# A change to a kernel

A Trainium2 kernel in raw Bass. Each change is traced through the code before it is run; then its result is given, and at the end why.

## The inputs

From the reference program:

~~~python
D_MODEL = 1024
BATCH = 1
SEQ = 256
DEPTH = 2
CTX_LEN = 256
GRID_W = 64
MLA_HEADS = 8
QK_NOPE_DIM = 64
QK_ROPE_DIM = 32
QK_HEAD_DIM = QK_NOPE_DIM + QK_ROPE_DIM
V_HEAD_DIM = 64
Q_LORA_RANK = 256
KV_LORA_RANK = 128
MLA_OUT = MLA_HEADS * V_HEAD_DIM
CONV_DIM = 512
CONV_K = 3
IN_SPLITS = [Q_LORA_RANK,
             Q_LORA_RANK + KV_LORA_RANK,
             Q_LORA_RANK + KV_LORA_RANK + QK_ROPE_DIM,
             Q_LORA_RANK + KV_LORA_RANK + QK_ROPE_DIM + CONV_DIM,
             Q_LORA_RANK + KV_LORA_RANK + QK_ROPE_DIM + 2 * CONV_DIM]
D_IN = Q_LORA_RANK + KV_LORA_RANK + QK_ROPE_DIM + 3 * CONV_DIM
KV_COL_START = Q_LORA_RANK
KV_COL_END = Q_LORA_RANK + KV_LORA_RANK + QK_ROPE_DIM
MIX_WIDTH = MLA_OUT + CONV_DIM
D_FF = 2816
N_MOD = 9
ROPE_BASE = 10000.0
EPS = 1e-6
Q_BLOCK = 128
ATTN_SCALE = 1.0 / math.sqrt(QK_HEAD_DIM)
HEAD_DIM = 64
ROPE_THETA = 10000.0
NEG_INF = -1e30
NA_HEADS = 8
NA_WIN_H = 8
NA_WIN_W = 16
DIFF_HEADS = 4
SWA_BLOCK = 128
def setup_inputs(seed=0):
    out = dict(first_inputs(seed))
    for name, value in second_inputs(seed + 1).items():
        if name != "x":
            out[name + "_2"] = value
    return out
def setup_inputs(seed=0):
    import zlib
    import numpy as np
    out = dict(_drawn_inputs(seed))
    spreads = {}
    factors = {'ctx': 3.274,
     'b_ada': 2.979,
     'q_norm_w': 8.0,
     'kv_norm_w': 8.0,
     'norm1_g_2': 5.319,
     'norm2_g_2': 4.097,
     'na_rpb_2': 8.0,
     'diff_lambda_2': 4.436,
     'diff_subln_g_2': 4.998,
     'swa_sink_2': 8.0}
    for name, (base, spread) in spreads.items():
        noise = np.random.default_rng([zlib.crc32(name.encode()), seed]).standard_normal(out[name].shape)
        drawn = base * np.exp(spread * noise) if base else spread * noise
        out[name] = __import__('jax').numpy.asarray(drawn.astype(out[name].dtype))
    for name, factor in factors.items():
        out[name] = (out[name] * factor).astype(out[name].dtype)
    return out
~~~

## The kernel

This version passes the check below. Parts that the changes do not touch are left out, as marked.

~~~python
from contextlib import ExitStack
from functools import lru_cache
import concourse.bass as bass
import numpy as np
from concourse import mybir
F32 = mybir.dt.float32
F32R = mybir.dt.float32r
U32 = mybir.dt.uint32
BF16 = mybir.dt.bfloat16
ALU = mybir.AluOpType
ACT = mybir.ActivationFunctionType
AX = mybir.AxisListType.X
P = 128
D = 1024
KC = D // P
TL, TC = 256, 256
T = TL + TC
LAT, CTX = slice(0, TL), slice(TL, T)
# ... lines 19 to 23 left out
QK, NOPE, ROPE, VD = 96, 64, 32, 64
# ... lines 25 to 38 left out
HD = 64
# ... lines 40 to 42 left out
PH, NKEYS, TOPK = 8, 128, 16
# ... lines 44 to 53 left out
SUB = 8
BLOCK = 16
GROUP = 8
UP_BANKS = (0, 1, 6)
KEY_BANK, TURN_BANK = 2, 7
OUT_BANKS = 6
X_BANKS = ((0, 1), (6, 7))
WORK = 22016
# ... lines 62 to 80 left out
ORDER = {0: (3, 2, 0, 1), 1: (0, 1)}
PICKED = 3
DENSE = {0: 3 * P, 1: TL}
# ... lines 84 to 88 left out
def routing_units(l):
    tile, between, blocks = (16, 2, DENSE[0] // BLOCK) if l == 0 else (28, 4, DENSE[1] // BLOCK)
    first = tile * len(ORDER[l])
    tiles = [range(j * tile, j * tile + tile) for j in range(len(ORDER[l]))]
    gates = [range(first + b * between, first + b * between + between) for b in range(blocks)]
    return tiles, gates, range(first + blocks * between, NKEYS)
# ... lines 95 to 97 left out
def routing_panels(l):
    tiles, gates, rest = routing_units(l)
# ... lines 100 to 115 left out
def picked_places():
    tiles, gates, rest = routing_units(0)
# ... lines 118 to 121 left out
def picked_unit(place):
    kind, k, c = place
    tiles, gates, rest = routing_units(0)
# ... lines 125 to 145 left out
    before = [k for k in range(q) if row_buffer(k) == row_buffer(q)]
# ... lines 147 to 149 left out
    before = row_before(q)[0]
# ... lines 151 to 156 left out
def split_beside(l):
    tiles, gates, rest = routing_units(l)
    return [units[-1] for units in gates] if l == 1 else list(rest[1:-2:2])
# ... lines 160 to 167 left out
    before = 0 if l == 0 else NKEYS - len(split_beside(0))
# ... lines 169 to 176 left out
class Plan:
    def __init__(self):
# ... lines 179 to 203 left out
        for l, name in ((0, "even"), (1, "odd")):
# ... lines 205 to 215 left out
            for j in range(len(tiles)):
                self.key_unit[l, j] = self.use(name, f"peer_keys_{l}", 0, UNIT, 16 + keys[j] + 3)
                first = 0 if j == 0 else tiles[j - 1][keys_at(l, j - 1)] // 2
# ... lines 219 to 248 left out
class Steps:
    def __init__(self, eng, sem):
        self.eng, self.sem, self.n = eng, sem, 0
# ... lines 252 to 256 left out
    def link(self, ins):
        self.count(ins)
        self.wait()
def first_places():
    at, out = 0, []
    for first, last, width in PAIR_BLOCKS:
# ... lines 263 to 268 left out
def spread(ap, axis, n):
    ap = ap.unsqueeze(axis)
    return ap.to_broadcast([n if i == axis else s for i, s in enumerate(ap.shape)])
def build(nc, d, out_dram, stop=None):
    plan = Plan()
    lay, n_params = param_layout()
    with ExitStack() as ctx:
        sb = lambda name, shape: ctx.enter_context(nc.sbuf_tensor(name, shape, F32))
        sem = lambda name: ctx.enter_context(nc.semaphore(name))
# ... lines 278 to 280 left out
        def high_low(name, shape, at, floats=0):
            return nc.alloc_sbuf_tensor_at(name, shape, F32R, offset=at + 4 * floats)
# ... lines 283 to 285 left out
        work, work_at = placed("work", [P, WORK])
        ring_low = high_low("weight_ring_low", [P, SLOTS, UNIT], ring_at)
        h_low = high_low("h_low", [P, KC, T], h_at)
# ... lines 289 to 300 left out
        ps = [ctx.enter_context(nc.psum_tensor(f"bank{b}", [P, 512], F32)) for b in range(BANKS)]
        gates_dram = nc.dram_tensor("gates", [T // BLOCK, P, NKEYS * BLOCK], F32, kind="Internal").ap()
# ... lines 303 to 310 left out
        def scratch():
            at = [0]
            def take(*shape):
                n = int(np.prod(shape))
                v = work[:, at[0]:at[0] + n]
                at[0] += n
                assert at[0] <= WORK, at[0]
# ... lines 318 to 323 left out
        turn_iota = ps[TURN_BANK][:, 3 * P:]
# ... lines 325 to 361 left out
        context_copied, values_copied = sem("context_copied"), sem("values_copied")
        lora_ready, conv_input, conv_ready = sem("lora_ready"), sem("conv_input"), sem("conv_ready")
        scores_done, max_ready, exp_done = sem("scores_done"), sem("max_ready"), sem("exp_done")
        probs_turned, turned_copied = sem("probs_turned"), sem("turned_copied")
        probs_joined = sem("probs_joined")
        outs_done, rows_ready = sem("outs_done"), sem("rows_ready")
        inverses_ready, pairs_scaled = sem("inverses_ready"), sem("pairs_scaled")
        inverses_turned, inverses_copied = sem("inverses_turned"), sem("inverses_copied")
# ... lines 370 to 376 stand in the diff
        gelu_ready = sem("gelu_ready")
        gelu_stored = [sem(f"gelu_stored{b}") for b in range(2)]
        gelu_loaded = [sem(f"gelu_loaded{b}") for b in range(4)]
        gate_spread, gate_copied, x_turned, final_loaded = sem("gate_spread"), sem("gate_copied"), sem("x_turned"), sem("final_loaded")
        final_added, final_weighted, final_squared, final_bias = (sem(f"final_{n}") for n in ("added", "weighted", "squared", "bias"))
        final_rooted, final_inverted, first_scaled, second_scaled = (sem(n) for n in ("final_rooted", "final_inverted", "first_scaled", "second_scaled"))
        out_stored = sem("out_stored")
        stages = []
# ... lines 385 to 421 left out
        h_high = high_low("h_high", [P, KC, T], work_at, high_at)
        in_high = high_low("in_high", [P, 2, UNIT], work_at, high_at + KC * T)
        assert high_at + KC * T + 2 * UNIT <= WORK
        ffn_low = high_low("ffn_low", [P, FC, T], work_at)
        ffn_high_first = high_low("ffn_high", [P, FC - 1, T], work_at, FC * T)
        out_high = high_low("out_high", [P, 2, FH * P], h_at)
        ffn_high_last = high_low("ffn_high_last", [P, T], h_at, 2 * FH * P)
        assert (2 * FC - 1) * T <= WORK and 2 * FH * P + T <= KC * T
        out_first = high_low("out_first", [P, FH * P], work_at, high_at + KC * T)
# ... lines 431 to 441 left out
        mixer_w_high = high_low("mixer_w_high", [P, 2, UNIT], work_at, 2 * T)
        assert 2 * T + 2 * UNIT <= shared_at
        mla_q, mla_k = take(HEADS, T), take(HEADS, T)
        mix_h_high = high_low("mix_h_high", [P, KC, T], work_at, shared_at)
        mix_w_high = high_low("mix_w_high", [P, 2, UNIT], work_at, shared_at + KC * T)
# ... lines 447 to 461 left out
        proj_wide = high_low("proj_wide", [P, 2, D], work_at, WORK - 2 * D)
        proj_more = high_low("proj_more", [P, 2, D], work_at, gb_at + CC * T)
        assert gb_at + 2 * CC * T + T == WORK - 2 * D
# ... lines 465 to 467 left out
        parts_high["even"] = high_low("parts_even", [P, KC, T], work_at, shared_at + 12 * T)
        proj_even = high_low("proj_even", [P, 2, D], work_at, shared_at + 20 * T)
        even_high_at = shared_at + 12 * 4 * T // 2
        even_h_high = high_low("even_h_high", [P, KC, T], work_at, even_high_at)
        assert even_high_at + KC * T <= WORK
# ... lines 473 to 479 left out
        odd_h_high = high_low("odd_h_high", [P, KC, T], work_at, odd_high_at)
        assert odd_high_at + KC * T + 4 * D <= WORK
        parts_high["odd"] = odd_h_high
        proj_odd = high_low("proj_odd", [P, 4, D], work_at, odd_high_at + KC * T)
# ... lines 484 to 515 left out
        cand, cand2 = (work[:, pick_at2 + k * PH * SUMS:pick_at2 + (k + 1) * PH * SUMS].rearrange("p (h n) -> p h n", h=PH) for k in range(2))
        same = nc.alloc_sbuf_tensor_at("same", [P, PH, TOPK, TOPK], BF16, offset=work_at + 4 * pick_at2)
        keyed = nc.alloc_sbuf_tensor_at("keyed", [P, PH, TOPK, TOPK], BF16, offset=work_at + 4 * pick_at2 + 2 * PH * TOPK * TOPK)
        places = nc.alloc_sbuf_tensor_at("places", [P, 2, PH, TOPK], BF16, offset=work_at + 4 * (pick_at2 + HP * NKEYS))
# ... lines 520 to 524 left out
        soft, soft_sum, soft_inv = take(PH, TOPK), take(PH), take(PH)
        routed = take(3, T)
        peer_high_at = 15744
        gelu_at = peer_high_at + KC * T
        gelu_parts = {l: work[:, gelu_at:gelu_at + 4 * t].rearrange("p (a b t) -> p a b t", a=2, b=2) for l, t in ((0, DENSE[0]), (1, T))}
        assert gelu_at + 4 * T <= WORK
        peer_h_high = high_low("peer_h_high", [P, KC, T], work_at, peer_high_at)
        query_w_high = high_low("query_w_high", [P, 2, UNIT], work_at, down_at)
# ... lines 533 to 538 stand in the diff
        take = scratch()
        gate_rest = take(2, T // BLOCK, GROUP, BLOCK)
        gelu_nears = {1: take(2, 2, T)}
        gelu_far = h[:, 0:4, :].rearrange("p (a b) t -> p a b t", a=2)
        gates_size = DENSE[0] * GROUP
        gate_part = lambda at: work[:, at:at + gates_size].rearrange("p (b f k) -> p b f k", b=DENSE[0] // BLOCK, f=GROUP)
        gate_first = gate_part(0), gate_part(HP * T)
        near_at = gates_size
        gelu_nears[0] = work[:, near_at:near_at + 4 * DENSE[0]].rearrange("p (a b t) -> p a b t", a=2, b=2)
        first_low_at = near_at + 4 * DENSE[0]
        row0 = HP * T - HP * P - D
        assert first_low_at + DENSE[0] <= row0
        down_ats = {0: HP * T + gates_size, 1: down_at}
        down_highs = {l: high_low(f"down_high_{l}", [P, 2, 2, D], work_at, down_ats[l]) for l in range(2)}
        assert down_at + 4 * D <= peer_high_at
        hidden_high = high_low("hidden_high", [P, 2, 2, T], work_at, peer_high_at)
        hidden_low = high_low("hidden_low", [P, 2, 2, T], work_at, peer_high_at + 4 * T)
        first_hidden = high_low("first_hidden", [P, 4, TL], work_at, down_at + 4 * D)
        first_high = high_low("first_high", [P, DENSE[0]], work_at, down_ats[0] + 4 * D)
        first_low = high_low("first_low", [P, DENSE[0]], work_at, first_low_at)
        assert down_at + 4 * D + 4 * TL <= peer_high_at and down_ats[0] + 4 * D + DENSE[0] <= peer_high_at
        def hidden_parts(l, m, k):
# ... lines 561 to 564 left out
            return hidden_high[:, m % 2, k, 0:DENSE[l]], hidden_low[:, m % 2, k, 0:DENSE[l]]
        third_high = dict(
            ffn=high_low("third_ffn", [P, UNIT], work_at, (FC - 4) * T), mix=high_low("third_mix", [P, UNIT], work_at, shared_at + 2 * HEADS * T),
            even=high_low("third_even", [P, UNIT], work_at, shared_at + 8 * T), odd=high_low("third_odd", [P, UNIT], work_at, odd_high_at + KC * T),
            pee=high_low("third_peer", [P, UNIT], work_at, gelu_at))
        assert UNIT == 4 * T and gelu_at + UNIT <= WORK
        def gates_in(l, g):
            return gate_first[g % 2] if l == 0 else gate_rest[:, g % 2, 0:DENSE[1] // BLOCK]
        sum_rows, out_rows = (work[:, 2 * T + k * 2 * D:2 * T + (k + 1) * 2 * D].rearrange("p (a b) -> p a b", a=2) for k in range(2))
# ... lines 574 to 577 left out
        picked_h = work[:, peer_high_at:peer_high_at + KC * T].rearrange("p (k t) -> p k t", k=KC)[:, :, picked_tokens]
        picked_sum = h[:, :, picked_tokens]
        pick_at = gelu_at + 4 * DENSE[0]
        picked_acts, pick_gates, pick_at_f = (work[:, pick_at + k * P:pick_at + k * P + P] for k in range(3))
        pick_index = work[:, pick_at + 3 * P:pick_at + 4 * P].bitcast(U32)
        assert pick_at + 4 * P <= WORK
        def picked_row(q):
            b = row_buffer(q)
            if b == 2 * ROW_BUFFERS:
                return work[:, row0 - D:row0]
            if b > 2 * ROW_BUFFERS:
                late = HP * T + (b - 2 * ROW_BUFFERS - 1) * D
                return work[:, late:late + D]
            row = work[:, row0 + b * D:row0 + b * D + D] if b < ROW_BUFFERS else params[:, (b - ROW_BUFFERS) * D:(b - ROW_BUFFERS + 1) * D]
            return row
        assert lay["bias"] == (0, ROW_BUFFERS * D)
        def gelu_in(l, m, k):
            return (gelu_nears[l] if m % 4 < 2 else gelu_far)[:, m % 2, k, 0:DENSE[l]]
        def head_half(ap, n, c, cols):
            return ap[64 * n:64 * n + 64, c, cols]
        def high_of(name):
            return dict(ffn=(h_high, in_high), mix=(mix_h_high, mix_w_high), even=(even_h_high, mixer_w_high),
                        odd=(odd_h_high, mixer_w_high), pee=(peer_h_high, query_w_high))["even" if name == "even" else name[:3]]
# ... lines 601 to 606 left out
        def weight_unit(name, s, k):
            if name[:3] == "ffn":
                return plan.in_unit[name][k]
            first = dict(mix="in_{}", even="even_in", odd="odd_in", peer="peer_q_{}")[name.split("_")[0]]
# ... lines 611 to 742 left out
        def _(sp):
            first = lay["ident"][0]
            sp.dma_start(params[:, first:], d["params"][:, first:]).then_inc(params_loaded, 16)
            sp.dma_start(x[:, :, LAT], d["x"]).then_inc(x_loaded, 16)
# ... lines 747 to 756 left out
            def peer_loads(name, l, t):
                nt, b0, t0, p0 = t // P, at[name]["peer"], at[name]["ptile"], plan.panel0[name]
                t = DENSE[l]
                e0, blocks, stored0 = b0 * NKEYS, t // BLOCK, b0 * DENSE[0] // BLOCK
                gates, up = routing_units(l)[1], routing_panels(l)[2]
# ... lines 762 to 768 left out
                def load_gelu(m):
                    sp.wait_ge(gelu_stored[m % 2], 16 * (b0 * PAIRS // 2 + m // 2 + 1))
                    dst = gelu_nears[l] if m % 4 < 2 else gelu_far
                    sp.dma_start(dst[:, m % 2, :, 0:t], gelu_dram[m, :, :, 0:t]).then_inc(gelu_loaded[m % 4], 16)
                def load_gates(g, half):
                    part = slice(half * blocks // 2, (half + 1) * blocks // 2)
                    src = gates_dram[part, :, g * GROUP * BLOCK:(g + 1) * GROUP * BLOCK].rearrange("b s k -> s b k")
                    sp.dma_start(gates_in(l, g)[:, part].rearrange("p b f k -> p b (f k)"), src).then_inc(gates_loaded[g % 2], 16)
# ... lines 777 to 781 left out
                for u in range(plan.up_unit[l, 0] + SLOTS, down0 + SLOTS):
# ... lines 783 to 787 left out
                    if u - SLOTS in pair_of:
# ... lines 789 to 795 left out
                        for half in range(2):
                            if kept == blocks and j == gates_kept + half + (1 if l == 1 else 2):
                                for b in range(2):
                                    sp.wait_ge(gates_stored[b], 16 * (stored0 + (blocks if l == 0 or half else blocks // 2)) // 2)
# ... lines 800 to 824 left out
            while u < len(plan.loads) and plan.loads[u][0] in names:
                name = plan.loads[u][0]
                if u == plan.in_unit["ffn1_0"][2]:
                    sp.dma_start(params[:, 0:first], d["params"][:, 0:first]).then_inc(tables_loaded, 16)
# ... lines 829 to 855 left out
        def _(pe):
            mm = nc.tensor.matmul
# ... lines 858 to 1012 left out
            def out_product(name, t):
                b0, order, high = at[name]["parts"], parts_order(name), parts_high[name]
                p0, j0 = at[name]["pooled"], at[name]["pooled_proj"]
                def proj_ready(dc):
                    if dc < pooled_proj(name):
                        pe.wait_ge(proj_pooled, j0 + dc + 1)
                    else:
                        pe.wait_ge(proj_split, b0 - j0 + dc - pooled_proj(name) + 1)
                late = len(parts_of(name)[0][max(parts_of(name)[0])])
                def product(dc, places):
                    slot = proj_unit(name, dc) % SLOTS
                    for k in places:
# ... lines 1025 to 1027 left out
                        elif dc == 0 or k >= KC - late:
                            pe.wait_ge(parts_split, b0 - p0 + k - len(pooled_parts(name)) + 1)
# ... lines 1030 to 1045 left out
            def attention(name, beside_first_scores=lambda: None):
                jobs, dsts, subs = job_lists[name]
                n, m0, ns = 2 * len(jobs), at[name]["tile"], len(subs)
                def scores(i):
# ... lines 1050 to 1052 left out
                    mm(ps[m % 4][:, 0:j["nk"]], j["q"][q], j["k"], start=True, stop=True).then_inc(scores_done, 1)
# ... lines 1054 to 1169 left out
            def mix_stage(name, s):
# ... lines 1171 to 1187 left out
                for tt in range(4):
                    pe.wait_ge(bank_free, f0 + p - BANKS + 1)
                    mm(ps[p % BANKS][:, 0:CONV], mla_ckv[:, tt * P:tt * P + P], ring[:, u % SLOTS, CONV:2 * CONV],
# ... lines 1191 to 1221 left out
            def peer_stage(name, s):
# ... lines 1223 to 1226 left out
                t, b0 = DENSE[l], at[name]["peer"]
                blocks, e0, g0 = t // BLOCK, b0 * NKEYS, b0 * DENSE[0] // BLOCK
                tiles, gates, rest = routing_units(l)
                down_high = down_highs[l]
                def key_scores(j):
# ... lines 1232 to 1237 left out
                    for b in range(4):
                        for k in range(4):
                            hp = 4 * b + k
                            i = mm(ps[KEY_BANK + b][:, k * P:k * P + P], pq[:, tt, hp, :], block_of(u, hp), start=True, stop=True)
                        i.then_inc(panel_done, 1)
                def turn_h():
                    pe.wait_ge(keys_scored, 4 * (t0 + 1))
                    for k, part in enumerate((peer_h_high, h_low)):
                        for kc in range(KC):
                            i = nc.tensor.transpose(ps[KEY_BANK + 2 * k + kc // 4][:, kc % 4 * P:kc % 4 * P + P],
                                                    part[:, kc, picked_tokens].bitcast(F32), ident)
                    i.then_inc(h_turned, 1)
                def turn_picks(j, dense):
                    pe.wait_ge(picks_ready, t0 + j + 1)
                    wait_for(pe, routed_copied, r0 + dense)
                    for k in range(3):
                        i = nc.tensor.transpose(ps[TURN_BANK][:, k * P:k * P + P], picks[:, k].rearrange("p a b -> p (a b)"), ident)
                    i.then_inc(panel_done, 1)
                def gate_half(q):
                    b = q // 2
                    pe.wait_ge(marks_weighted, 2 * g0 + q + 1)
                    for c in range(2):
# ... lines 1260 to 1267 stand in the diff
                    if n in split_beside(l):
                        pe.wait_ge(up_split_dve, splits_before(l) + split_beside(l).index(n) + 1)
                    else:
                        pe.wait_ge(up_split, pool_splits(l, gates, n))
                    if n >= 3:
                        pe.wait_ge(gelu_ready, e0 + n - 2)
                    for kc in range(KC):
                        w = slice(n % 2 * D + kc * P, n % 2 * D + kc * P + P)
                        o = split_product(ps[UP_BANKS[n % 3]][:, 0:t], up_high[:, n % 3, kc * P:kc * P + P], ring_low[:, slot, w],
                                          peer_h_high[:, kc, 0:t], h_low[:, kc, 0:t], kc == 0, kc == KC - 1)
# ... lines 1278 to 1297 left out
                def rows_product(n, half, tiles=range(2)):
                    m, k, slot, high, low = down_parts(n)
                    for tt in tiles:
                        tok, w = slice(tt * P, tt * P + P), slice(half * COLS, half * COLS + COLS)
                        o = split_product(ps[2 + 2 * tt + half][:, :], high[:, tok], low[:, tok], down_high[:, m % 2, k, w],
                                          ring_low[:, slot, k * D + half * COLS:k * D + half * COLS + COLS], n == 0, n == NKEYS - 1)
                    return o
                def chunk_product(n, dc):
                    m, k, slot, high, low = down_parts(n)
                    w = slice(k * D + dc * P, k * D + dc * P + P)
                    return split_product(ps[dc][:, 0:t], down_high[:, m % 2, k, dc * P:dc * P + P], ring_low[:, slot, w],
                                         high, low, n == 0, n == NKEYS - 1)
                def spread_gate():
                    pe.wait_ge(gelu_ready, e0 + NKEYS)
                    for kc in range(KC):
                        i = mm(ps[kc // 4][:, kc % 4 * P:kc % 4 * P + P], s["gate"][:, kc, 0:1].to_broadcast([P, P]), ident, start=True, stop=True)
# ... lines 1314 to 1358 left out
                pe.wait_ge(gates_copied, 4 * (g0 + blocks))
# ... lines 1360 to 1375 left out
        def _(act):
# ... lines 1377 to 1578 left out
            def root(name, k, dst, panel, bank, cols, width):
                act.wait_ge(panel_done, plan.panel0[name] + panel + 1)
                A(dst, ps[bank][:, 0:cols], ACT.Sqrt, bias=eps[:, 0:1], scale=1.0 / width).then_inc(root_ready, 1)
# ... lines 1582 to 1636 left out
            def peer_stage(name, s):
                l, t, t0, p0 = s["l"], s["t"], at[name]["ptile"], plan.panel0[name]
                t, b0 = DENSE[l], at[name]["peer"]
                blocks, e0, g0 = t // BLOCK, b0 * NKEYS, b0 * DENSE[0] // BLOCK
                keys, picked, up, behind = routing_panels(l)
                tiles, gates, rest = routing_units(l)
# ... lines 1643 to 1649 left out
                def gelu(n):
                    act.wait_ge(panel_done, p0 + 16 + up[n] + 1)
                    wait_for(act, gelu_stored[n // 2 % 2], 16 * (b0 * PAIRS // 2 + n // 4))
# ... lines 1653 to 1659 left out
                def copy_gates(q):
                    b = q // 2
                    if q % 2 == 0:
                        wait_for(act, gates_stored[b % 2], 16 * (g0 // 2 + b // 2))
                    for c in range(2 * (q % 2), 2 * (q % 2) + 2):
                        act.wait_ge(gates_done, 4 * (g0 + b) + c + 1)
# ... lines 1666 to 1671 left out
                def weigh_marks(q):
                    act.wait_ge(marks_ready, 2 * g0 + q + 1)
# ... lines 1674 to 1676 left out
                    i.then_inc(marks_weighted, 1)
# ... lines 1678 to 1711 left out
                if l == 0:
                    for b in range(2):
                        act.wait_ge(gates_stored[b], 16 * blocks // 2)
# ... lines 1715 to 1766 left out
        def _(dve):
            V = nc.vector
            steps = Steps(dve, dve_step)
            link = steps.link
            bias_all = params[:, lay["b_ada"][0]:lay["b_ada"][0] + MODS]
            def take_rounds(name, rounds, first=0):
                for k, r in enumerate(rounds, first):
# ... lines 1774 to 1777 left out
                    V.tensor_tensor(tiles(mods[:, chunks, :]),
                                    ps[5 + m % 2][:, :].rearrange("p (c j r) -> p j c r", j=TILES, r=32)[:, :, :, 0:2],
                                    tiles(spread(bias_all[:, chunks], 2, 2)), ALU.add).then_inc(mods_ready, 1)
# ... lines 1781 to 1826 left out
            def second_gains():
# ... lines 1828 to 1833 left out
                part = h[:, KC - 1, 0:2 * HD]
# ... lines 1835 to 1837 left out
                V.tensor_reduce(lam_tmp[:, 0:2], part.rearrange("p (a b) -> p a b", a=2), AX, ALU.add).then_inc(lam_sums, 1)
# ... lines 1839 to 1862 left out
            def norm_stage(name, s):
                t, tiles = s.get("t", TL), s.get("t", TL) // P
                r = ps[s["scale_bank"]][:, 0:t]
                first = s["before"] == "mods"
# ... lines 1867 to 1971 left out
            def attention(name, beside_first_scores=lambda: None):
                jobs, dsts, subs = job_lists[name]
                n, m0, ns = 2 * len(jobs), at[name]["tile"], len(subs)
                def maximum(i):
                    m, (job, t) = m0 + i, step_at(i)
                    j = jobs[job]
                    k, bank = m % 8, ps[m % 4]
# ... lines 1979 to 1990 left out
                    else:
                        V.tensor_reduce(neg_max[:, k:k + 1], bank[:, 0:j["nk"]], AX, ALU.max, negate=True).then_inc(max_ready, 1)
                def join_probs(i):
                    m, nk = m0 + i, jobs[step_at(i)[0]]["nk"]
                    k, first, second = m % 8, probs[:, (m - 1) % 4, 0:nk], probs[:, m % 4, 0:nk]
# ... lines 1996 to 1999 left out
                    V.scalar_tensor_tensor(first, second, factor, first, ALU.mult, ALU.add).then_inc(probs_joined, 1)
# ... lines 2001 to 2066 left out
            def mix_stage(name, s):
# ... lines 2068 to 2070 left out
                for p, (dst, cols) in enumerate(((mla_cq[:, 0], t), (mla_cq[:, 1], t), (mla_ckv, T))):
                    arrived(name, p)
                    V.tensor_copy(dst[:, 0:cols], ps[p][:, 0:cols]).then_inc(bank_free, 1)
# ... lines 2074 to 2078 left out
                V.tensor_tensor(mla_kpe[pe_rows, LAT], a[pe_rows], b[pe_rows], ALU.add).then_inc(bank_free, 1)
# ... lines 2080 to 2126 left out
            def rotated_chunks(name, s, p, dst, chunks, ctx_too, scale=1.0):
                last = 9 if name == "even" else 5
                for c in range(chunks):
# ... lines 2130 to 2133 left out
                    V.tensor_tensor(dst[:, c, LAT], a, b, ALU.add).then_inc(bank_free, 1)
# ... lines 2135 to 2138 left out
            def copied_panels(name, p, dsts, s=None, shift=0):
                for k, dst in enumerate(dsts):
# ... lines 2141 to 2144 left out
                    V.tensor_copy(dst, src).then_inc(bank_free, 1)
# ... lines 2146 to 2204 left out
            def peer_stage(name, s):
# ... lines 2206 to 2214 left out
                b0, e0, r0 = at[name]["peer"], at[name]["peer"] * NKEYS, at[name]["rtile"]
                blocks, g0 = DENSE[l] // BLOCK, b0 * DENSE[0] // BLOCK
                gates, behind = routing_units(l)[1], routing_panels(l)[3]
# ... lines 2218 to 2235 left out
                def make_rows():
                    dve.wait_ge(rows_half, 2)
                    for k in range(2):
                        part = picked_h[:, 4 * k:4 * k + 4, :]
                        i = V.tensor_tensor(part, part, ps[KEY_BANK + 2 + k][:, :].rearrange("p (a b) -> p a b", a=4), ALU.add)
                    i.then_inc(rows_made, 1)
                def subtract(dst, src, high):
                    return V.tensor_tensor(dst, src, high.bitcast(F32), ALU.subtract)
                for j, tt in enumerate(ORDER[l]):
# ... lines 2245 to 2280 left out
                    for first, last, width in PAIR_BLOCKS:
                        sums = cand[:, :, at16:at16 + (last - first) * width].rearrange("p h (a b) -> p h a b", b=width)
                        i = V.tensor_tensor(sums, spread(v[:, :, 0, first:last], 3, width), spread(v[:, :, 1, 0:width], 2, last - first), ALU.add)
                        if first == 0:
                            i.then_inc(keys_read, 1)
                        at16 += (last - first) * width
                    link(i)
                    top16(each(f16, PH), each(fi16, PH), each(cand, PH), each(cand2, PH))
                    V.tensor_tensor(soft, f16, f16[:, :, 0:1].to_broadcast([P, PH, TOPK]), ALU.subtract).then_inc(softmax_in, 1)
                    beside_routing()
                    link(V.tensor_scalar(mask_u, fi16, 4, None, ALU.logical_shift_right))
                    link(V.tensor_scalar(mask_u, mask_u, -float(1 << 23), float(131 << 23), ALU.mult, ALU.add))
                    link(V.tensor_scalar(mask_u, mask_u.bitcast(F32), -1.0, None, ALU.add))
                    link(V.tensor_tensor(second_u, fi16, mask_u, ALU.bitwise_and))
                    steps.count(V.tensor_copy(places[:, 1], second_u))
                    link(V.tensor_tensor(places[:, 0], fi16, second_u, ALU.subtract))
                    idx = i16f.rearrange("p (h m) k -> p h m k", m=2)
                    for m in range(2):
                        link(V.tensor_tensor(same[:, :, :, :], spread(places[:, m], 2, TOPK), spread(pick_table[:, m], 1, PH), ALU.is_equal))
                        beside_routing()
                        link(V.tensor_tensor(keyed[:, :, :, :], same[:, :, :, :], spread(idx[:, :, m, :], 3, TOPK), ALU.mult))
                        if m == 0 and j - (l == 0) > 0:
                            dve.wait_ge(routed_copied, r0 + j - (l == 0))
                        link(V.tensor_reduce(picks[:, m], keyed.rearrange("p h a k -> p h k a"), AX, ALU.add))
                    beside_routing()
                    dve.wait_ge(softmax_out, t0 + j + 1)
                    link(V.tensor_reduce(soft_sum, soft, AX, ALU.add))
                    link(V.reciprocal(soft_inv, soft_sum))
                    if dense:
                        V.tensor_tensor(picks[:, 2], soft, spread(soft_inv, 2, TOPK), ALU.mult).then_inc(picks_ready, 1)
                        continue
                    first_key, second_key = (picks[:, m].rearrange("p a b -> p (a b)") for m in range(2))
                    link(V.scalar_tensor_tensor(pick_at_f, first_key, float(NKEYS), second_key, ALU.mult, ALU.add))
                    V.tensor_copy(pick_index, pick_at_f).then_inc(index_ready, 1)
                    V.tensor_tensor(pick_gates.rearrange("p (a b) -> p a b", a=PH), soft, spread(soft_inv, 2, TOPK), ALU.mult).then_inc(picks_ready, 1)
                dve.wait_ge(routed_copied, r0 + DENSE[l] // P)
                def marks(q):
# ... lines 2318 to 2341 stand in the diff
                ud, q0 = plan.unit0[f"down_{l}"], p0 + 16 + behind
                def weigh(m):
                    for k in range(2):
                        n = 2 * m + k
                        g = n // GROUP
                        if n % GROUP == 0:
                            dve.wait_ge(gates_loaded[g % 2], 32 * (b0 * (NKEYS // GROUP // 2) + g // 2 + 1))
                        if k == 0:
                            dve.wait_ge(gelu_loaded[m % 4], 16 * (b0 * (PAIRS // 4) + m // 4 + 1))
                        hidden = gelu_in(l, m, k).rearrange("p (b c) -> p b c", c=BLOCK)
                        V.tensor_tensor(hidden, hidden, gates_in(l, g)[:, :, n % GROUP, :], ALU.mult).then_inc(hidden_made, 1)
                def split_hidden(m, k):
                    dve.wait_ge(hidden_rounded, e0 + 2 * m + k + 1)
                    high, low = hidden_parts(l, m, k)
                    subtract(low, gelu_in(l, m, k), high).then_inc(hidden_ready, 1)
                def split_down(m):
                    slot = (ud + m) % SLOTS
                    dve.wait_ge(down_rounded, e0 + 2 * m + 2)
                    subtract(ring_low[:, slot, 0:D], ring[:, slot, 0:D], down_highs[l][:, m % 2, 0, :]).then_inc(down_split_dve, 1)
                ends = [q for place, q in picked_at.items() if place[0] == "rest"]
                if l == 0:
                    for n in routing_units(0)[2]:
                        if n + 1 in split_beside(0):
                            split_up(n + 1)
# ... lines 2366 to 2405 left out
        def _(pool):
            G = nc.gpsimd
            steps = Steps(pool, pool_step)
            def mix_stage(name, s):
# ... lines 2410 to 2417 left out
                for c, n in segments:
                    steps.count(G.tensor_scalar(y(c, n), u(c, n), w[:, 1, c:c + 1], None, ALU.mult))
                for k, src, dst in ((0, dict(b=-1), dict(a=1)), (2, dict(a=1), dict(b=-1))):
                    for c, n in segments:
                        part = conv_part[:, 0:TL - 1]
                        steps.wait()
                        steps.link(G.tensor_scalar(part, u(c, n, **src), w[:, k, c:c + 1], None, ALU.mult))
                        steps.count(G.tensor_tensor(y(c, n, **dst), y(c, n, **dst), part, ALU.add))
                steps.wait()
                for c, n in segments:
                    i = G.tensor_tensor(y(c, n), y(c, n), seg(mla_gb, c, n, 0, 0), ALU.mult)
                i.then_inc(conv_ready, 1)
            def mixer_stage(name, s):
                ns, b0, j0 = len(job_lists[name][2]), at[name]["pooled"], at[name]["pooled_proj"]
                pairs, w = parts_of(name)[0], T if name == "even" else TL
                def make_proj(dc):
# ... lines 2434 to 2437 left out
                    G.tensor_copy(high, ring[:, slot, cols]).then_inc(proj_begun, 1)
                    pool.wait_ge(proj_begun, j0 + dc + 1)
                    G.tensor_tensor(ring_low[:, slot, cols], ring[:, slot, cols], high.bitcast(F32), ALU.subtract).then_inc(proj_pooled, 1)
                def make_part(kc):
                    k, high = parts_order(name).index(kc), parts_high[name][:, kc, 0:w]
                    G.tensor_copy(high, h[:, kc, 0:w]).then_inc(parts_begun, 1)
                    pool.wait_ge(parts_begun, b0 + k + 1)
                    G.tensor_tensor(h_low[:, kc, 0:w], h[:, kc, 0:w], high.bitcast(F32), ALU.subtract).then_inc(parts_pooled, 1)
# ... lines 2446 to 2450 left out
                for p in sorted(pairs):
                    if not ns and 1 <= p <= 4:
                        make_proj(p - 1)
                    if p == max(pairs):
                        continue
# ... lines 2456 to 2460 left out
            def peer_stage(name, s):
                l, b0 = s["l"], at[name]["peer"]
                e0 = b0 * NKEYS
                def gather(q):
                    before, n = row_before(q)
                    pool.wait_ge(index_ready, 1)
                    if before is not None:
                        pool.wait_ge(picked_done, before + 1)
                    elif row_buffer(q) > 2 * ROW_BUFFERS:
                        for b in range(2):
                            pool.wait_ge(gates_stored[b], 16 * (DENSE[0] // BLOCK) // 2)
                    k, rows = q % SLOT_PICKS, d["up_rows"] if q < SLOT_PICKS else d["down_rows"]
# ... lines 2473 to 2478 stand in the diff
                        w = slice(n % 2 * D, n % 2 * D + D)
# ... lines 2480 to 2485 stand in the diff
                ud = plan.unit0[f"down_{l}"]
                for m in range(PAIRS):
                    slot = (ud + m) % SLOTS
                    pool.wait_ge(down_rounded, e0 + 2 * m + 1)
                    G.tensor_tensor(ring_low[:, slot, D:], ring[:, slot, D:], down_highs[l][:, m % 2, 1, :].bitcast(F32), ALU.subtract)\
                        .then_inc(down_split, 1)
                    if l == 0 and m == 0:
                        pool.wait_ge(panel_done, plan.panel0[name] + 16 + routing_panels(l)[3])
# ... lines 2494 to 2496 left out
                if l == 0:
                    after, norm = norm_of[name]
                    total = squares_of(after, norm, 0)
                    for k in range(1, POOLED + 1):
# ... lines 2501 to 2503 left out
                        G.tensor_tensor(total, total, squares_of(after, norm, k), ALU.add).then_inc(squares_pooled, 1)
            none = lambda name, s: None
            G.memset(ones[:, :], 1.0).then_inc(ones_ready, 1)
# ... lines 2507 to 2523 left out
def lay_out(a):
# ... lines 2525 to 2530 left out
    def tokens(v):
# ... lines 2532 to 2540 left out
    every = np.concatenate([w[l].T for w in (a["w_ada"], a["w_mod_2"]) for l in range(2)])
    d["mod_w"] = every[P * PER_ROUND * len(EARLY):].reshape(-1, 2, P, D).transpose(0, 2, 1, 3).reshape(-1, P, UNIT)
    n_kv = QRANK + KVRANK
    for l in range(2):
# ... lines 2545 to 2552 left out
        low = n_kv - NOPE + np.arange(P)
        cols = [np.arange(n_kv), low] + [chunk(c) for c in range(CC)]
# ... lines 2555 to 2592 left out
    part = {}
# ... lines 2594 to 2636 left out
~~~

## The check

Each version is built for the chip and then run in the instruction-level simulator with its race detector on. The run must end, and the outputs must be finite and agree with the reference within bounds. A version can fail by a data race, a semaphore race, a deadlock, NaN or inf, wrong values, a read of memory that it has not written, or a refusal by the build. The simulator fills memory that was never written with NaN and refuses most reads of bytes that still belong to an earlier tile.

## Change 1, to the kernel above

~~~diff
--- before.py
+++ after.py
@@ -370,7 +370,8 @@
         sub_squared, sub_rooted, sub_scaled = sem("sub_squared"), sem("sub_rooted"), sem("sub_scaled")
         keys_scored, keys_read, picks_ready = sem("keys_scored"), sem("keys_read"), sem("picks_ready")
         softmax_in, softmax_out, routed_copied = sem("softmax_in"), sem("softmax_out"), sem("routed_copied")
-        marks_ready, marks_weighted = sem("marks_ready"), sem("marks_weighted")
+        marks_ready, marks_weighted, marks_high = sem("marks_ready"), sem("marks_weighted"), sem("marks_high")
+        gates_begun, gates_parted = sem("gates_begun"), sem("gates_parted")
         gates_done, gates_copied = sem("gates_done"), sem("gates_copied")
         gates_stored = [sem(f"gates_stored{b}") for b in range(2)]
         gates_loaded = [sem(f"gates_loaded{b}") for b in range(2)]
@@ -533,6 +534,10 @@
         up_high = high_low("up_high", [P, 3, D], params_at, lay["bias"][0])
         take = scratch()
         first_mark, second_mark = take(2, SUB, P), take(2, SUB, P)
+        mark_rows = high_low("mark_rows", [P, 2, SUB, P], work_at, 2 * SUB * P)
+        gate_high, gate_low = work[:, 0:TL], ps[TURN_BANK][:, 0:TL]
+        mark_pairs = [part[:, :, TL:T].rearrange("p t (a k) -> p t a k", a=2) for part in (peer_h_high, h_low)]
+        assert SUB == KC and TL == 2 * P
         gate_tiles = {1: take(2, NKEYS, BLOCK)}
         at8 = lambda n: work[:, HP * T:HP * T + n]
         gate_tiles[0] = at8(2 * NKEYS * BLOCK).rearrange("p (a b c) -> p a b c", a=2, b=NKEYS)
@@ -1260,8 +1265,12 @@
                         bank = KEY_BANK + 2 * (q % 2) + c
                         wait_for(pe, gates_copied, 4 * (g0 + b - 1) + 2 * (q % 2) + c + 1)
                         for k in range(4):
-                            i = mm(ps[bank][:, k * P:k * P + P], second_mark[:, q % 2, 4 * c + k], first_mark[:, q % 2, 4 * c + k],
-                                   start=True, stop=True)
+                            dst = ps[bank][:, k * P:k * P + P]
+                            if l == 0:
+                                i = mm(dst, second_mark[:, q % 2, 4 * c + k], first_mark[:, q % 2, 4 * c + k], start=True, stop=True)
+                                continue
+                            for a in range(2):
+                                i = mm(dst, mark_rows[:, q % 2, 4 * c + k], mark_pairs[q % 2][:, 4 * c + k, a], start=a == 0, stop=a == 1)
                         i.then_inc(gates_done, 1)
                 def up(n):
                     slot = plan.up_unit[l, n // 2] % SLOTS
@@ -2318,24 +2327,41 @@
                     wait_for(dve, gates_done, 4 * g0 + 2 * (q - 1))
                     tokens = slice(q * SUB, q * SUB + SUB)
                     every = spread(turn_iota, 1, SUB)
-                    V.tensor_tensor(second_mark[:, q % 2], every, spread(routed[:, 1, tokens], 2, P), ALU.is_equal)
-                    first = first_mark[:, q % 2]
+                    V.tensor_tensor((second_mark if l == 0 else mark_rows)[:, q % 2], every, spread(routed[:, 1, tokens], 2, P), ALU.is_equal)
+                    first = first_mark[:, q % 2] if l == 0 else mark_pairs[q % 2][:, :, 1]
                     V.tensor_tensor(first, every, spread(routed[:, 0, tokens], 2, P), ALU.is_equal).then_inc(marks_ready, 1)
-                    if l == 0:
-                        return
-                    dve.wait_ge(marks_ready, 2 * g0 + q + 1)
-                    V.tensor_tensor(first, first, spread(routed[:, 2, tokens], 2, P), ALU.mult).then_inc(marks_weighted, 1)
+                def part_gates():
+                    rounded = high_low("gate_rounded", [P, TL], work_at)
+                    link(V.tensor_copy(rounded[:, :], routed[:, 2, LAT]))
+                    subtract(gate_low, routed[:, 2, LAT], rounded[:, :]).then_inc(gates_parted, 1)
+                def low_marks(q):
+                    dve.wait_ge(gates_parted, 1)
+                    dve.wait_ge(marks_high, q + 1)
+                    low = mark_pairs[q % 2][:, :, 1]
+                    V.tensor_tensor(low, low.bitcast(F32), spread(gate_low[:, q * SUB:q * SUB + SUB], 2, P), ALU.mult).then_inc(marks_weighted, 1)
                 def split_up(n):
                     slot = plan.up_unit[l, n // 2] % SLOTS
                     w = slice(n % 2 * D, n % 2 * D + D)
                     dve.wait_ge(up_rounded, e0 + n + 1)
                     subtract(ring_low[:, slot, w], ring[:, slot, w], up_high[:, n % 3, :]).then_inc(up_split_dve, 1)
+                if l == 1:
+                    part_gates()
                 marks(0)
+                if l == 1:
+                    marks(1)
+                    low_marks(0)
+                    split_up(split_beside(l)[0])
+                    low_marks(1)
                 for q in range(2 * blocks):
-                    if q + 1 < 2 * blocks:
+                    if l == 0 and q + 1 < 2 * blocks:
                         marks(q + 1)
-                    if l == 1 and q % 2 == 0:
-                        split_up(split_beside(l)[q // 2])
+                    if l == 1:
+                        if q + 2 < 2 * blocks:
+                            marks(q + 2)
+                        if q % 2 and q + 1 < 2 * blocks:
+                            split_up(split_beside(l)[(q + 1) // 2])
+                        if q + 2 < 2 * blocks:
+                            low_marks(q + 2)
                     if l == 0:
                         for c in range(1 + q % 2):
                             picked_product(picked_at["half", q, c])
@@ -2473,6 +2499,15 @@
                     G.indirect_dma_start(picked_row(q), None, rows, bass.IndirectOffsetOnAxis(ap=pick_index[:, k:k + 1], axis=0))\
                         .then_inc(rows_gathered[row_buffer(q)], 16)
                 beside = split_beside(l)
+                gates = routing_units(l)[1]
+                mark_behind = {gates[q // 2][2 * (q % 2) + (q == 0)]: q for q in range(2 * len(gates))} if l == 1 else {}
+                def high_marks(q):
+                    g0 = b0 * DENSE[0] // BLOCK
+                    pool.wait_ge(marks_ready, 2 * g0 + q + 1)
+                    pool.wait_ge(gates_parted, 1)
+                    pair = mark_pairs[q % 2]
+                    G.tensor_tensor(pair[:, :, 0], pair[:, :, 1].bitcast(F32), spread(gate_high[:, q * SUB:q * SUB + SUB], 2, P), ALU.mult)\
+                        .then_inc(marks_high, 1)
                 for n in range(NKEYS):
                     if n not in beside:
                         slot = plan.up_unit[l, n // 2] % SLOTS
@@ -2480,6 +2515,8 @@
                         pool.wait_ge(up_rounded, e0 + n + 1)
                         G.tensor_tensor(ring_low[:, slot, w], ring[:, slot, w], up_high[:, n % 3, :].bitcast(F32), ALU.subtract)\
                             .then_inc(up_split, 1)
+                    if n in mark_behind:
+                        high_marks(mark_behind[n])
                     for q in range(SLOT_PICKS):
                         if l == 0 and gathered_behind(q) == n:
                             gather(q)
~~~

### Trace

1. Hunks in order.
 - Three semaphores are added: `marks_high`, `gates_begun`, `gates_parted`.
 - Views are added. `mark_rows` is F32R over floats 2048..4096 of `work`. `gate_high` is floats 0..256, `gate_low` is bank 7 columns 0..256, and `mark_pairs` is the columns TL:T of `peer_h_high` and `h_low`.
 - PE `gate_half`: for l == 1, two accumulating F32R products per token replace one F32 product.
 - DVE: `part_gates`, `low_marks`, a changed `marks`, and a new loop order for l == 1.
 - Pool: `mark_behind` and `high_marks` are interleaved with the up splits.

2. Semaphores. `gates_begun` has no printed wait or increment, so it is inert. `gates_parted` gets one increment, in l == 1 only, and is waited for at 1. `marks_high` gets 32 increments, q = 0..31, and is waited for at q + 1. `marks_ready` gains one per `marks`, as before. In l == 1 `marks_weighted` moves from the end of `marks` to `low_marks`, still one per q. With g0 = 384 // 16 = 24, the PE wait `2 * g0 + q + 1` runs from 49 to 80, and the counts agree.

3. Addresses. `first_mark` takes 2·8·128 = 2048 floats, so `second_mark` is 2048..4096. `mark_rows` is exactly that range, and `gate_tiles[1]` starts at 4096. `gate_high` lies in `first_mark`, which l == 1 no longer uses under that name. Each element of `mark_pairs` is [P, 8, 2, 128], taken from 256 columns of eight chunks. The l == 1 up product reads `peer_h_high[:, kc, 0:t]` with t = 256, and the same columns of `h_low`. The marks occupy 256..512, so they do not touch its operands.

4. Legality. `rounded` is F32R and written by a copy from F32. `gate_low` is an F32 write to PSUM by DVE. `low_marks` has one SBUF and one PSUM input, and `marks` has one PSUM input (`turn_iota`). The Trainium skill's PSUM page allows VectorE at most one tensor input from PSUM, and bars GpSimd from PSUM. Pool reads only `gate_high` and the pair, all SBUF, so both rules hold. Both PE operands are F32R.

5. Bank 7. Does `gate_low` destroy live data or collide? `turn_picks` writes columns 0..384 and ACT copies them out. DVE passes `routed_copied, r0 + DENSE[l] // P` before `part_gates`, and the iota sits in 384..512. Gate halves use banks 2..5, up uses 0, 1 and 6. No printed l == 1 gate access by PE reaches bank 7.

6. Accumulation. For k = 0, a = 0 starts and a = 1 adds. The start for k = 1 clears the bank's bits, not its data, and group k = 0 is already closed. The sum is mark·rounded + mark·(gate − rounded), which is the gate to the precision of the split. The values stand.

7. Reuse of slots. `marks(q)` waits for `4 * g0 + 2 * (q - 1)`. Each half adds 2, so this means halves 0..q−2 are done. `marks(2)` waits for 98, which is half 0; `marks(17)` for half 15; `marks(31)` for 156, half 29. That covers rows and pair of parity q % 2. `high_marks(q)` waits for `marks_ready` and so inherits the same wait. `low_marks(q)` overwrites slot 1 in place only after `marks_high` reaches q + 1, that is after Pool read it. PE waits for `marks_weighted`, which follows rows, high and low. Every hand-off within the marks is ordered.

8. Same-engine read after write on DVE. `link` waits between the copy and the subtract, and `gates_parted` is waited for before `gate_low` is read. Pool's wait on `gates_parted` covers `gate_high`, since the linked copy precedes the subtract.

9. Pool order. In l == 1 gates[b] is 56 + 4b .. 59 + 4b, and the beside units are 59, 63, … 119. `mark_behind` gives 57→0, 58→1, 60→2, 62→3, 64→4, … 116→30, 118→31. No key is a beside unit and none is repeated, so all 32 run.

10. Deadlock? Up buffers rotate by three, so rounding n plausibly needs up(n−3). Half 0 needs split 57, hence up(54). Half 1 needs `split_up(59)`, hence up(56). Half 2 needs split 60, hence up(57). Half 3 needs splits 62 and 63, hence up(60). In return up(61) follows `high_marks(2)`, so half 0 must precede it on PE, and up(63) follows `marks(3)`, so half 1 must precede it. Half 2 must precede up(65), half 3 up(67). At the end half 31 needs split 118 and `split_up(119)`, hence up(116), and no later mark waits for it. Issuing each block's halves among its own four units meets all of these. The exact PE and ACT interleaving is left out; the printed constraints have no cycle.

11. Early gate loads. `gate_rest` begins at float 0. For l == 1, `load_gates(0, 0)` would write floats 0..1024, and the wait for half 0 asks for only `blocks // 2` stored blocks. Before the change those floats held `first_mark[:, 0]`, last read by half 30. Now Pool reads `gate_high` in 0..256 until `high_marks(31)`. Can the load pass it? That turns on the slot wait at `j == gates_kept + half + 1`, in lines left out. If that wait follows half 31, `marks_weighted` puts Pool's last read before it; if it follows only half 30, it does not. The printed lines do not show a failure.

12. Column tails of `peer_h_high` and `h_low`. Later writes to that space (`hidden_high`, from `peer_high_at`) belong to the down phase, after the up products. Earlier users precede the l == 1 norm and routing that DVE itself finishes. The tail is therefore idle during the gates.

13. Weighing: no certain fault emerges. The riskiest new access is Pool's read of `gate_high` against the early gate load. Its writer side is closed by `pool.wait_ge(gates_parted, 1)`, and its later overwrite rests on the left-out slot wait. Second is the tighter PE, Pool and DVE interlock, which closes for halves placed among their own units. The forecast is a pass, with a race as the chief alternative.

Verdict before the run: it passes the check (chance of passing: 66 in 100).

### Result

The version read memory that it had not written, or went out of bounds.

~~~text
RuntimeError: Attempt to read data for sbuf tensor work (id: 9) accessed memory that's potentially conflicting with
  - gate_rounded_40142 (line 282, 
~~~

## Trying a fix

The message, cut after "(line 282,", refuses a read through `work` because its bytes belong to `gate_rounded`. That tensor is created in `part_gates` by `high_low("gate_rounded", [P, TL], work_at)`, floats 0..256, and `V.tensor_copy(rounded[:, :], ...)` writes it. `gate_high = work[:, 0:TL]` names the same floats, and `high_marks` reads them through it. The semaphore order is sound, but the reader uses the wrong tensor. The change's `gate_high` line set this off. DVE's own subtract reads through `rounded`, and the marks use the tensors that wrote them, so the slip stands once. A repair needs one F32R tensor for writer and readers, with a `bitcast(F32)` on Pool. Starting it at float `SUB * P` also settles the doubt of step 11: the second half of the gate load, which overwrites 1024..2048, waits for every stored block.

~~~diff
--- before.py
+++ after.py
@@ -536,5 +536,6 @@
         first_mark, second_mark = take(2, SUB, P), take(2, SUB, P)
         mark_rows = high_low("mark_rows", [P, 2, SUB, P], work_at, 2 * SUB * P)
-        gate_high, gate_low = work[:, 0:TL], ps[TURN_BANK][:, 0:TL]
+        gate_high = high_low("gate_rounded", [P, TL], work_at, SUB * P)
+        gate_low = ps[TURN_BANK][:, 0:TL]
         mark_pairs = [part[:, :, TL:T].rearrange("p t (a k) -> p t a k", a=2) for part in (peer_h_high, h_low)]
         assert SUB == KC and TL == 2 * P
@@ -2332,7 +2333,6 @@
                     V.tensor_tensor(first, every, spread(routed[:, 0, tokens], 2, P), ALU.is_equal).then_inc(marks_ready, 1)
                 def part_gates():
-                    rounded = high_low("gate_rounded", [P, TL], work_at)
-                    link(V.tensor_copy(rounded[:, :], routed[:, 2, LAT]))
-                    subtract(gate_low, routed[:, 2, LAT], rounded[:, :]).then_inc(gates_parted, 1)
+                    link(V.tensor_copy(gate_high[:, :], routed[:, 2, LAT]))
+                    subtract(gate_low, routed[:, 2, LAT], gate_high[:, :]).then_inc(gates_parted, 1)
                 def low_marks(q):
                     dve.wait_ge(gates_parted, 1)
@@ -2507,5 +2507,5 @@
                     pool.wait_ge(gates_parted, 1)
                     pair = mark_pairs[q % 2]
-                    G.tensor_tensor(pair[:, :, 0], pair[:, :, 1].bitcast(F32), spread(gate_high[:, q * SUB:q * SUB + SUB], 2, P), ALU.mult)\
+                    G.tensor_tensor(pair[:, :, 0], pair[:, :, 1].bitcast(F32), spread(gate_high[:, q * SUB:q * SUB + SUB].bitcast(F32), 2, P), ALU.mult)\
                         .then_inc(marks_high, 1)
                 for n in range(NKEYS):
~~~

Writer, subtract and Pool now share one tensor, so no read through `work` meets `gate_rounded` bytes. Floats 1024..1280 lie in `first_mark`, unused for l == 1 and below `mark_rows`; the load over them waits for all stores, which follow half 31. Semaphore counts are unchanged. The remaining risk is a fault that the early stop hid: the interlock of PE, Pool and DVE around left-out lines, bank 7, or the column tails holding the marks. A pass is more likely than not. Chance of passing: 73 in 100.

The patched version passed the check.

The pass confirms that one shared tensor clears the refusal; the patched version was not run on a chip. The naming edits only quiet the check: order and values stay the same. The patched version also makes the move to float `SUB * P`, so its pass does not settle the doubt of step 11 about floats 0 to 255. The `wait_ge` that the move relies on is printed, but the `load_gates` call behind it and the stores it counts are in left-out lines, so that the load comes after Pool's last read is inferred. No part of the change is given up.

## Why change 1 failed

The deciding rule is in the check's text: most reads of bytes that still belong to an earlier tile are refused. `high_low` returns `nc.alloc_sbuf_tensor_at(...)`, a tensor of its own. Before the change, `first_mark` was both written and read as a view of `work`, so these bytes never changed names between a write and its read. By the code a chip would read the right floats, since the linked copy precedes the subtract that raises `gates_parted`, unless the early gate load of step 11 overtakes Pool's last read.

The trace in hindsight. Step 8 went wrong: "Pool's wait on `gates_parted` covers `gate_high`, since the linked copy precedes the subtract." It settled the order but assumed that writing `rounded` counts as writing `gate_high`. Step 3 had noted only that `gate_high` lies in `first_mark`, and step 4 checked Pool's operand for memory alone. No step compared the name of the write with the name of the read, although both were printed in the diff.

Step 13 named the right access, Pool's read of `gate_high`, but feared only the early gate load. Its sentence "Its writer side is closed by `pool.wait_ge(gates_parted, 1)`" repeats the mistake of step 8, since the wait closes the order but not the ownership. The patched version moves `gate_high` out of the first half of that load, so its pass does not tell whether step 11's race was real. The counts in steps 2, 7 and 9 recount correctly.

To carry over. When a change places a new named tensor over a work buffer, compare the name used by each read of those bytes with the name used by the last write to them before that read. A semaphore orders the accesses but does not pass ownership between overlapping names in this checker.
